# A change to a kernel

A Trainium2 kernel in raw Bass for eight cores. Each change is traced through the code before it is run; then its result is given, and at the end why.

## The inputs

From the reference program:

~~~python
D_MODEL = 1024
BATCH = 8
SEQ = 4096
DEPTH = 2
N_EVEN = (DEPTH + 1) // 2
N_ODD = DEPTH // 2
RMS_EPS = 1e-5
LN_EPS = 1e-5
D_FF = 4 * D_MODEL
GM_WIDTH = D_MODEL
GM_GROUPS = 8
GM_CH = GM_WIDTH // GM_GROUPS
GM_CHUNK = 128
SSM_D_INNER = D_MODEL
SSM_HEADDIM = 64
SSM_HEADS = SSM_D_INNER // SSM_HEADDIM
SSM_GROUPS = 4
SSM_STATE = 128
SSM_CONV = 4
SSD_CHUNK = 128
SSM_CONV_DIM = SSM_D_INNER + 2 * SSM_GROUPS * SSM_STATE
IN_EVEN = 2 * GM_WIDTH + SSM_D_INNER + SSM_CONV_DIM + SSM_HEADS
MIX_EVEN = GM_WIDTH + SSM_D_INNER
ATTN_HEADS = 16
ATTN_KV_HEADS = 2
ATTN_HEAD_DIM = 64
ATTN_WINDOW = 128
ATTN_BLOCK = ATTN_WINDOW
QKV_DIM = (ATTN_HEADS + 2 * ATTN_KV_HEADS) * ATTN_HEAD_DIM
kernel_name = "hybrid_gmlp_ssd_swa_sinks"
def setup_inputs(seed: int = 0) -> dict:
    key = jax.random.key(seed)
    ks = jax.random.split(key, 24)
    nrm = jax.random.normal
    f32 = jnp.float32
    dt0 = jnp.exp(jax.random.uniform(ks[10], (N_EVEN, SSM_HEADS), f32, np.log(1e-3), np.log(1e-1)))
    return {
        "x": nrm(ks[0], (BATCH, SEQ, D_MODEL), f32),
        "norm_mix_g": 1.0 + 0.02 * nrm(ks[1], (DEPTH, D_MODEL), f32),
        "norm_mlp_g": 1.0 + 0.02 * nrm(ks[2], (DEPTH, D_MODEL), f32),
        "final_norm_g": 1.0 + 0.02 * nrm(ks[3], (D_MODEL,), f32),
        "w_in_even": nrm(ks[4], (N_EVEN, D_MODEL, IN_EVEN), f32) * D_MODEL ** -0.5,
        "w_out_even": nrm(ks[5], (N_EVEN, MIX_EVEN, D_MODEL), f32) * MIX_EVEN ** -0.5,
        "gm_ln_g": 1.0 + 0.02 * nrm(ks[6], (N_EVEN, GM_WIDTH), f32),
        "gm_ln_b": 0.02 * nrm(ks[7], (N_EVEN, GM_WIDTH), f32),
        "gm_w_s": nrm(ks[8], (N_EVEN, GM_GROUPS, GM_CHUNK, GM_CHUNK), f32) * 0.5 * GM_CHUNK ** -0.5,
        "gm_b_s": 1.0 + 0.02 * nrm(ks[9], (N_EVEN, GM_GROUPS, GM_CHUNK), f32),
        "ssm_conv_w": nrm(ks[11], (N_EVEN, SSM_CONV, SSM_CONV_DIM), f32) * SSM_CONV ** -0.5,
        "ssm_conv_b": 0.02 * nrm(ks[12], (N_EVEN, SSM_CONV_DIM), f32),
        "ssm_dt_bias": dt0 + jnp.log(-jnp.expm1(-dt0)),
        "ssm_a_log": jnp.log(jax.random.uniform(ks[13], (N_EVEN, SSM_HEADS), f32, 1.0, 16.0)),
        "ssm_d": 1.0 + 0.1 * nrm(ks[14], (N_EVEN, SSM_HEADS), f32),
        "ssm_norm_g": 1.0 + 0.02 * nrm(ks[15], (N_EVEN, SSM_D_INNER), f32),
        "w_qkv": nrm(ks[16], (N_ODD, D_MODEL, QKV_DIM), f32) * D_MODEL ** -0.5,
        "b_qkv": 0.02 * nrm(ks[17], (N_ODD, QKV_DIM), f32),
        "w_o": nrm(ks[18], (N_ODD, ATTN_HEADS * ATTN_HEAD_DIM, D_MODEL), f32) * (ATTN_HEADS * ATTN_HEAD_DIM) ** -0.5,
        "b_o": 0.02 * nrm(ks[19], (N_ODD, D_MODEL), f32),
        "attn_sinks": 0.5 * nrm(ks[20], (N_ODD, ATTN_HEADS), f32),
        "w_up": nrm(ks[21], (DEPTH, D_MODEL, D_FF), f32) * D_MODEL ** -0.5,
        "w_down": nrm(ks[22], (DEPTH, D_FF, D_MODEL), f32) * D_FF ** -0.5,
    }
~~~

## The kernel

This version passes the check below. Parts that the changes do not touch are left out, as marked.

~~~python
import numpy as np
from contextlib import ExitStack
import concourse.bass as bass
import concourse.mybir as mybir
from concourse.bass_utils import run_bass_kernel_spmd
F32 = mybir.dt.float32
BF16 = mybir.dt.bfloat16
AF = mybir.ActivationFunctionType
ALU = mybir.AluOpType
AX = mybir.AxisListType
PP_GMIX0, PP_GMLP0, PP_GMIX1, PP_GMLP1 = 0, 8, 16, 24
PP_CONVW, PP_CONVB, PP_BQ, PP_BK, PP_NG, PP_LNG, PP_LNB = 32, 96, 112, 120, 121, 129, 137
NPP = 145
BC_GF, BC_BO, BC_BV, BC_DTB, BC_ALOG, BC_DSK, BC_SINK = 0, 1024, 2048, 2176, 2192, 2208, 2224
NBC = 2240
# ... lines 16 to 19 left out
NWM, NWD = 4, 2
# ... lines 21 to 24 left out
    def at(self, t, k=0):
        return self.sem, (t * self.per + k + 1) * self.unit
    def inc(self, t, k=0):
        assert self.given == t * self.per + k, (self.given, t, k)
        self.given += 1
        return self.sem, self.unit
# ... lines 31 to 41 left out
def plan():
    pts = []
    def add(name, side=0, first=(), last=()):
        pts.append([name, list(first), list(last), side])
    for oc in range(16):
        add("cv%d" % oc, 1 if oc >= 4 and oc not in (5, 8) else 0, [oc // 4] if oc % 4 == 0 else [], [oc // 4] if oc % 4 == 3 else [])
    for i in range(8):
        add("z%d" % i, 0, [M_Z + i // 4] if i % 4 == 0 else [], [M_Z + i // 4] if i % 4 == 3 else [])
    for i in range(8):
        add("u%d" % i, 0, [M_U + i // 4] if i % 4 == 0 else [], [M_U + i // 4] if i % 4 == 3 else [])
    for i in range(8):
        add("v%d" % i, 2 if i == 7 else 0, [M_V + i] if i < 2 else [], [M_V + i - 6] if i >= 6 else [])
    for g in range(8):
        add("gm%d" % g, 1 if g in (2, 5) else 0)
    for s in range(1, 5):
        for g in range(4):
            add("s%d%d" % (s, g), 0 if (s, g) in ((1, 0), (4, 3)) else 1)
    for tc in range(4):
        add("wo%d" % tc, 0, range(M_WOUT, M_WOUT + 4) if tc == 0 else [], range(M_WOUT, M_WOUT + 4) if tc == 3 else [])
    add("ab", 4)
# ... lines 62 to 68 stand in the diff
    for n in range(34):
        add("at%d" % n, 1 if n < 32 and n % 4 else 0)
    for i in range(5):
        add("tl%d" % i, 1 if i < 4 else 0, [M_WO, M_WO + 1] if i == 0 else [], [M_WO, M_WO + 1] if i == 3 else [])
# ... lines 73 to 97 left out
def build(NT=8):
    nc = bass.Bass("TRN2", target_bir_lowering=False)
    st = ExitStack()
    nidx = norm_order(NT)
# ... lines 102 to 105 left out
    def sig(name, per, unit=1):
        return Sig(nc, st, name, per, unit)
    x_d = dram("x", [4096, 1024], F32, "ExternalInput")
    out_d = dram("out", [4096, 1024], F32, "ExternalOutput")
    w_in_d = dram("w_in", [1024, 5136], F32, "ExternalInput")
# ... lines 111 to 116 left out
    bc_d = dram("bc", [1, NBC], F32, "ExternalInput")
# ... lines 118 to 132 left out
    blk_m = [cut(w_in_d[:, c:c + 512]) for c in (3072, 3584, 4096, 4608, 2048, 2560, 0, 512, 1024, 1536)]
# ... lines 134 to 154 left out
    gains = sb("gains", [128, 40], F32)
    bc = sb("bc_sb", [128, 1, NBC], F32)
    ident_bf = sb("ident_bf", [128, 128], BF16)
    triu_f = sb("triu_f", [128, 128], F32)
# ... lines 159 to 162 left out
    gmWT = sb("gmWT", [128, 8, 128], BF16)
    gmR = sb("gmR", [128, 8, 128], F32)
    wdt = sb("wdt", [128, 8, 16], BF16)
    identD = sb("identD", [128, 16, 128], BF16)
# ... lines 167 to 174 left out
    vtok = sb("vtok", [128, 5, 128], BF16)
# ... lines 176 to 182 left out
    junk = sb("junk", [128, 1024], BF16)
    K = 1024
    SCR_BYTES = 60 * K
    scr = sb("scr", [128, SCR_BYTES // 2], BF16)
    def sview(off, shape, dt):
        n = 1
        for s in shape:
            n *= s
        nb = n * (4 if dt == F32 else 2)
        assert off % 4 == 0 and off + nb <= SCR_BYTES, (off, nb)
        v = scr[:, off // 2:(off + nb) // 2]
        if dt == F32:
            v = v.bitcast(F32)
        if len(shape) == 2:
            return v.rearrange("p (a b) -> p a b", b=shape[1])
        if len(shape) == 3:
            return v.rearrange("p (a b c) -> p a b c", b=shape[1], c=shape[2])
        return v
    guT = sview(0, [8, 512], BF16)
    xcT = sview(8 * K, [16, 512], BF16)
    wT = [sview(8 * K + i * 4 * K, [16, 128], BF16) for i in range(2)]
    xtok = sview(24 * K, [4, 1024], BF16)
    mixB = sview(24 * K, [4, 8, 128], BF16)
    Btok = sview(32 * K, [4, 512], BF16)
    sz = sview(36 * K, [4, 1024], BF16)
    vn = sview(44 * K, [4, 1024], BF16)
    t1 = [sview(44 * K + i * 4 * K, [1024], F32) for i in range(2)]
    gv = sview(52 * K, [2, 1024], F32)
    Eb = [yTm[:, 4 + 2 * i:6 + 2 * i, :].rearrange("p a b -> p (a b)").bitcast(F32) for i in range(2)]
    aR = sview(56 * K, [512], F32)
    acc = [sview(52 * K + i * 2 * K, [512], F32) for i in range(4)]
    xw = [yTm[:, 2 * i:2 * i + 2, :].rearrange("p a b -> p (a b)") for i in range(2)]
    qT = sview(0, [8, 512], BF16)
    aoT = sview(8 * K, [4, 8, 128], BF16)
    Pb = [sview(16 * K + i * K, [2, 256], BF16) for i in range(2)]
    PT = [sview(18 * K + i * K, [4, 128], BF16) for i in range(2)]
    attn = [sview(20 * K + i * 2 * K, [1024], BF16) for i in range(2)]
# ... lines 220 to 229 stand in the diff
    def bank16(b):
        return pairs[b // 2][:].bitcast(BF16)[:, (b % 2) * 1024:(b % 2 + 1) * 1024]
    def ppc(c):
        return pp[:, c:c + 1]
    def bcv(c, n):
        return bc[:, 0, c:c + n]
    def hs(a):
# ... lines 237 to 243 stand in the diff
    d_cast = [sig("d_cast%d" % i, 1, 16) for i in range(NWD)]
    d_fill = [sig("d_fill%d" % i, 1, 16) for i in range(NWD)]
    d_kept = [sig("d_kept%d" % i, 1, 16) for i in range(NWD)]
    x_in = [sig("x_in%d" % i, 2, 16) for i in range(2)]
    h_in = sig("h_in", 1, 16)
    o_out = [sig("o_out%d" % i, 1, 16) for i in range(4)]
    set_pool = sig("set_pool", 1)
    set_dve = sig("set_dve", 1)
    set_act = sig("set_act", 1)
    gm_tr = sig("gm_tr", 1)
    gm_wt = sig("gm_wt", 1)
    gm_rs = sig("gm_rs", 1)
    gm_r = sig("gm_r", 1)
# ... lines 257 to 263 left out
    v_nyt = sig("v_nyt", 1)
# ... lines 265 to 337 left out
    def view_m(t, b):
        return ring_m[(t * NBM + b) % NWM][:, 0:8 * cols_m[b]].rearrange("p (k c) -> p k c", c=cols_m[b])
    def view_d(t, b):
        return ring_d[(t * NBD + b) % NWD][:].rearrange("p (k c) -> p k c", c=512)
    def ready_m(t, b):
# ... lines 343 to 345 left out
        if t == 0:
            return m_cast[i % NWM].at(i // NWM)
        return m_fill[i % NWM].at(i // NWM - len(range(i % NWM, NBM, NWM)))
# ... lines 349 to 376 left out
    def hidden_free(t, u, L):
        q, r = divmod(u, 16)
# ... lines 379 to 397 stand in the diff
                sp.dma_start(out=out_d[t * 512 + c * 128:t * 512 + (c + 1) * 128, :], in_=h[t % 2][:, c, :]).then_inc(*o_out[c].inc(t))
        def keep_m(b):
            sp.wait_ge(*ready_m(0, b))
            n = 8 * cols_m[b]
            sp.dma_start(out=wscr_m[b, :, 0:n], in_=ring_m[b % NWM][:, 0:n]).then_inc(*m_kept[b % NWM].inc(b // NWM))
        def keep_d(b):
            sp.wait_ge(*ready_d(0, b))
            sp.dma_start(out=wscr_d[b], in_=ring_d[b % NWD][:]).then_inc(*d_kept[b % NWD].inc(b // NWD))
        def refill_m(t, b):
            i = t * NBM + b + NWM
            t2, b2 = divmod(i, NBM)
            if 0 < t2 < NT:
                sp.wait_ge(*m_kept[b2 % NWM].at(b2 // NWM))
                if t == 0:
                    sp.wait_ge(*m_kept[b % NWM].at(b // NWM))
                sp.wait_ge(*used_m(t, b))
                n = 8 * cols_m[b2]
                sp.dma_start(out=ring_m[i % NWM][:, 0:n], in_=wscr_m[b2, :, 0:n]).then_inc(*m_fill[i % NWM].inc(i // NWM - len(range(i % NWM, NBM, NWM))))
        def refill_d(t, b):
            i = t * NBD + b + NWD
            t2, b2 = divmod(i, NBD)
            if 0 < t2 < NT:
                sp.wait_ge(*d_kept[b2 % NWD].at(b2 // NWD))
                if t == 0:
                    sp.wait_ge(*d_kept[b % NWD].at(b // NWD))
                sp.wait_ge(*used_d(t, b))
                sp.dma_start(out=ring_d[i % NWD][:], in_=wscr_d[b2]).then_inc(*d_fill[i % NWD].inc(i // NWD - len(range(i % NWD, NBD, NWD))))
        def side(t, u):
            b = mlp_unit(u)[1]
            if t == 0 and NT > 1 and u == mlp_first_unit(b):
# ... lines 428 to 438 stand in the diff
                    for b in FIRST[name]:
                        keep_m(b)
                for b in LAST[name]:
                    refill_m(t, b)
                if t:
# ... lines 444 to 450 stand in the diff
                        load_x(t + 1, 1 + int(name[2:]) // 8)
                if name == "tl4":
                    if t:
                        store_out(t - 1)
                    if t + 1 < NT:
                        load_h(t + 1)
        for u in range(64):
            side(NT - 1, u)
        store_out(NT - 1)
# ... lines 460 to 467 stand in the diff
        pool.memset(mhalf[:], -0.5)
        pool.memset(sel[:], 0.0)
        pool.memset(dtA3[:], 0.0)
        pool.memset(maskf, 0.0).then_inc(*set_pool.inc(0))
        pool.wait_ge(*set_pool.at(0))
        pool.affine_select(out=ident_f, in_=ident_f, pattern=[[-1, 128]], compare_op=ALU.is_equal, fill=0.0, base=0, channel_multiplier=1)
        pool.affine_select(out=triu_f[:], in_=triu_f[:], pattern=[[1, 128]], compare_op=ALU.is_ge, fill=0.0, base=0, channel_multiplier=-1)
        pool.affine_select(out=mnegf, in_=mnegf, pattern=[[1, 128]], compare_op=ALU.is_ge, fill=NEG, base=0, channel_multiplier=-1)
# ... lines 476 to 482 stand in the diff
        pool.memset(maskb0[:, 0:128], NEG)
        pool.memset(prevT[:], 0.0)
        pool.memset(prev_bf[:], 0.0)
# ... lines 486 to 493 stand in the diff
                pool.wait_ge(*m_kept[b % NWM].at(b // NWM - 1))
            pool.dma_start(out=view_m(0, b), in_=blk_m[b]).then_inc(*m_cast[b % NWM].inc(b // NWM))
# ... lines 496 to 501 left out
        def pt(t, name):
            if t == 0:
                for b in LAST[name]:
                    if b + NWM < NBM:
                        cast_m(b + NWM)
                if name == "tl0":
                    for b in range(NWD):
                        cast_d(b)
            if t:
                for u in SIDE[name]:
                    side(t - 1, u)
                if name == "tl4":
                    final(t - 1, 3)
# ... lines 515 to 520 left out
        def rsqrt(out, in_, n, eps):
            pool.tensor_scalar(out=in_, in0=in_, scalar1=eps, scalar2=None, op0=ALU.add).then_inc(*g_eps.inc(g_eps.given))
            pool.wait_ge(*g_eps.at(g_eps.given - 1))
            return pool.tensor_tensor(out=out, in0=in_, in1=mhalf[:, 0:n], op=ALU.pow)
        def norm_r(q, t, c):
            i = nidx[q, t, c]
            pool.wait_ge(*a_nsq.at(i))
            rsqrt(nrs[:, i % 4:i % 4 + 1], nss[:, i % 4:i % 4 + 1], 1, 1024.0 * EPS).then_inc(*g_nrs.inc(i))
# ... lines 529 to 534 left out
        for c in range(4):
            norm_r("a", 0, c)
        for t in range(NT):
            for name in NAMES:
                if name[0] == "v" and int(name[1]) % 2:
                    tc = int(name[1]) // 2
                    pool.wait_ge(*v_mv.at(t, tc))
# ... lines 542 to 549 stand in the diff
                    pool.wait_ge(*a_u.at(t, g))
                    pool.tensor_tensor(out=guT[:, g, :], in0=acc[g % 2], in1=guT[:, g, :], op=ALU.mult).then_inc(*g_gm.inc(t, g))
                elif name[0] == "s":
                    tc, g = int(name[1]) - 1, int(name[2])
                    if g == 0:
# ... lines 555 to 560 left out
                        pool.tensor_tensor(out=hs(xw[tc % 2]), in0=hs(xtok[:, tc, :]), in1=bc16(dts[:, 9, tc * 16:(tc + 1) * 16]), op=ALU.mult).then_inc(*g_xw.inc(t, tc))
                    if g == 1:
# ... lines 563 to 567 left out
                        pool.tensor_tensor(out=hs(prevT[:]), in0=hs(prevT[:]), in1=bc16(dts[:, 8, tc * 16:(tc + 1) * 16]), op=ALU.mult).then_inc(*g_pm.inc(t, tc))
                    if g == 3:
                        pool.wait_ge(*v_pa.at(t, tc))
                        pool.wait_ge(*p_z.at(t, tc))
# ... lines 572 to 579 stand in the diff
                elif name[:2] == "at" and int(name[2:]) % 8 == 4:
                    if t + 1 < NT:
                        norm_r("a", t + 1, int(name[2:]) // 8)
                elif name[:2] == "tl" and name != "tl0":
                    norm_r("d", t, int(name[2]) - 1)
                if name == "tl0":
                    pool.wait_ge(*p_pv.at(t, 31))
                    pool.tensor_copy(out=kT[:, 0:128], in_=kT[:, 512:640]).then_inc(*g_kv.inc(t, 0))
                    pool.tensor_copy(out=vtok[:, 0, :], in_=vtok[:, 4, :]).then_inc(*g_kv.inc(t, 1))
                pt(t, name)
        for u in range(64):
            side(NT - 1, u)
# ... lines 592 to 603 stand in the diff
            if free:
                pe.wait_ge(*free)
            if i >= 2:
                pe.wait_ge(*v_nyt.at(i - 2))
            for j in range(8):
                m = pe.transpose(out=bank16(3 if q == "a" else 4 + i % 2)[:, j * 128:(j + 1) * 128], in_=ys[i % 2][:, j * 128:(j + 1) * 128], identity=ident_bf[:])
            m.then_inc(*p_nt.inc(i))
        def unit(t, u, L):
            q, blk, what = mlp_unit(u)
            r = u % 16
            if L:
# ... lines 615 to 617 left out
                elif t:
                    pe.wait_ge(*added(t - 1, 62 + u, 1))
                elif u == 0:
                    pe.wait_ge(*gm_r.at(7))
            else:
                w, ready, bk = view_m(t, M_MLP + blk), ready_m(t, M_MLP + blk), bank(u % 4)
# ... lines 624 to 627 left out
            if u == 0:
                pe.wait_ge(*v_nyt.at(nidx["d" if L else "b", t, 3]))
# ... lines 630 to 637 left out
        def pt(t, name):
            if t:
# ... lines 640 to 646 stand in the diff
                if oc % 4 == 0:
                    pe.wait_ge(*ready_m(t, M_XBC + oc // 4))
                if oc == 0:
                    pe.wait_ge(*v_nyt.at(nidx["a", t, 3]))
# ... lines 651 to 653 left out
                elif t:
                    pe.wait_ge(*v_wp.at(t - 1, 4 + oc))
# ... lines 656 to 666 stand in the diff
                    m.then_inc(*p_dt.inc(t))
                if t and oc == 1:
                    norm_t("d", t - 1, 3)
                pt(t, "cv%d" % oc)
            for i in range(8):
                n, tc = divmod(i, 4)
                w = view_m(t, M_Z + n)
# ... lines 674 to 685 left out
                if i < 4:
# ... lines 687 to 690 left out
                    for j in range(8):
                        m = pe.transpose(out=bank16(4 + i % 2)[:, j * 128:(j + 1) * 128], in_=xcT[:, j, cs], identity=ident_bf[:])
                    m.then_inc(*p_xt.inc(t, i))
                elif i < 6:
                    pe.wait_ge(*a_xc.at(t, 11))
                    pe.wait_ge(*a_xt.at(t, i - 2))
                    for c in range(2):
                        cs = slice((2 * (i - 4) + c) * 128, (2 * (i - 4) + c + 1) * 128)
# ... lines 699 to 704 stand in the diff
                if i % 4 == 0:
                    pe.wait_ge(*ready_m(t, M_U + i // 4))
# ... lines 707 to 710 left out
                if i == 4:
                    pe.wait_ge(*v_dt.at(t, 5))
                    pe.wait_ge(*a_bt.at(t, 1))
                    for tc in range(4):
                        pe.matmul(bank(4)[:, tc * 16:(tc + 1) * 16], lhsT=triu_f[:], rhs=dtA3[:, tc, 0:16], start=True, stop=True)
                    for tc in range(4):
                        m = pe.matmul(bank(4)[:, 64 + tc * 16:64 + (tc + 1) * 16], lhsT=triu_f[:, 127:128].to_broadcast([128, 128]), rhs=dtA3[:, tc, 0:16], start=True, stop=True)
                    m.then_inc(*p_ac.inc(t, 0))
                    for tc in range(4):
                        m = pe.matmul(bank(5)[0:96, tc * 128:(tc + 1) * 128], lhsT=dtA3[:, tc, :], rhs=triu_f[:], start=True, stop=True)
                    m.then_inc(*p_ac.inc(t, 1))
                pt(t, "u%d" % i)
            for i in range(8):
                tc, n = divmod(i, 2)
                w = view_m(t, M_V + n)
# ... lines 726 to 807 left out
            for tc in range(4):
                for n in range(2):
# ... lines 810 to 816 left out
                    elif i == 2:
                        pe.wait_ge(*v_t.at(t, 10))
                    elif i >= 3:
                        pe.wait_ge(*v_wo.at(t, i - 3))
                    pe.wait_ge(*v_mb.at(t, tc))
                    for k in range(16):
                        w = view_m(t, M_WOUT + 2 * n + k // 8)
# ... lines 824 to 828 left out
                if tc:
                    norm_t("b", t, tc - 1, free=v_pa.at(t, 3))
                pt(t, "wo%d" % tc)
            pt(t, "ab")
# ... lines 833 to 842 stand in the diff
                if i % 4 == 0:
                    pe.wait_ge(*ready_m(t, M_QKV + i // 4))
                if i == 0:
                    pe.wait_ge(*v_nyt.at(nidx["c", t, 3]))
# ... lines 847 to 851 left out
            w = view_m(t, M_QKV + 2)
# ... lines 853 to 863 left out
            def heads_t(tc):
                pe.wait_ge(*v_at.at(t, tc))
                pe.wait_ge(*v_pt.at(t, 8 * tc + 9 if tc < 3 else 31))
                for j in range(8):
                    m = pe.transpose(out=bank16(3)[:, j * 128:(j + 1) * 128], in_=attn[tc % 2][:, j * 128:(j + 1) * 128], identity=ident_bf[:])
# ... lines 869 to 871 left out
            for n in range(34):
                if n < 32:
                    tc, hd, e = heads(n)
# ... lines 875 to 883 left out
                if n >= 2:
                    i = n - 2
                    tc, hd, e = heads(i)
                    pe.wait_ge(*v_pt.at(t, i))
                    if i % 8 == 0:
                        pe.wait_ge(*(v_at.at(t, tc - 1) if tc else v_nyt.at(nidx["c", t, 3])))
# ... lines 890 to 893 left out
                if 0 <= n - 1 < 32:
# ... lines 895 to 902 left out
                    if i % 8 == 7 and t + 1 < NT:
                        pe.wait_ge(*v_nyt.at(nidx["a", t + 1, i // 8]))
                    for e in range(2):
                        for hf in range(2):
                            m = pe.transpose(out=bank16(2 + i % 2)[:, (2 * e + hf) * 128:(2 * e + hf + 1) * 128], in_=Pb[i % 2][:, e, hf * 128:(hf + 1) * 128], identity=ident_bf[:])
# ... lines 908 to 910 left out
                if n % 8 == 7 and t + 1 < NT:
                    norm_t("a", t + 1, n // 8, free=v_pt.at(t, n - 2))
                pt(t, "at%d" % n)
            for i in range(5):
                if i < 4:
                    for n in range(2):
                        if i == 0:
                            pe.wait_ge(*ready_m(t, M_WO + n))
                        w = view_m(t, M_WO + n)
# ... lines 920 to 923 left out
                        elif x < 4:
# ... lines 925 to 932 left out
                if i >= 2:
                    norm_t("d", t, i - 2, free=v_at.at(t, 3))
                pt(t, "tl%d" % i)
        norm_t("d", NT - 1, 3)
        for u in range(64):
            unit(NT - 1, u, 1)
    def scalar_program(act):
        act.wait_ge(*c_in[1].at(0))
        act.activation(out=aneg[:], in_=bcv(BC_ALOG, 16), func=AF.Exp).then_inc(*set_act.inc(0))
# ... lines 942 to 949 stand in the diff
            if i >= 2:
                act.wait_ge(*p_nt.at(i - 2))
            act.activation(out=ys[i % 2][:], in_=src, func=AF.Square, accum_out=nss[:, i % 4:i % 4 + 1]).then_inc(*a_nsq.inc(i))
        def unit(t, u, L):
# ... lines 954 to 963 left out
            elif L and q == 3 and what[2] == 1:
# ... lines 965 to 968 left out
                act.activation(out=junk[:], in_=h[t % 2][:, tc, :], func=AF.Square, accum_out=fst[:, tc, 0:1]).then_inc(*a_fs.inc(t, tc))
        late = []
        def pt(t, name):
            if t:
                for u in late + SIDE[name][:-1]:
                    unit(t - 1, u, 1)
# ... lines 975 to 983 stand in the diff
                if oc >= 4:
                    act.wait_ge(*a_xc.at(t, oc - 4))
                act.activation(out=acc[oc % 4], in_=bank(oc % 4), func=AF.Identity, bias=ppc(PP_CONVB + oc), scale=ppc(PP_CONVW + 48 + oc)).then_inc(*a_cv.inc(t, oc))
# ... lines 987 to 998 left out
            for i in range(8):
# ... lines 1000 to 1005 left out
                elif i < 6:
                    act.wait_ge(*p_bt.at(t, i - 4))
                    act.activation(out=Btok[:, 2 * (i - 4):2 * (i - 4) + 2, :], in_=bank16(4 + i % 2).rearrange("p (c n) -> p c n", n=512), func=AF.Copy).then_inc(*a_bt.inc(t, i - 4))
# ... lines 1009 to 1014 stand in the diff
                    act.activation(out=dts[:, 3, :], in_=dts[:, 2, :], func=AF.Ln, bias=1.0).then_inc(*a_dt.inc(t, 1))
# ... lines 1016 to 1077 left out
            for u in range(64):
                unit(t, u, 0)
# ... lines 1080 to 1087 stand in the diff
                pt(t, "q%d" % i)
            act.wait_ge(*p_q.at(t, 8))
            if t:
                act.wait_ge(*g_kv.at(t - 1, 0))
            act.activation(out=kT[:, 128:640], in_=bank(0), func=AF.Identity, bias=ppc(PP_BK)).then_inc(*a_q.inc(t, 8))
            pt(t, "kv")
            for n in range(34):
                if n < 32:
                    tc, hd, _ = heads(n)
# ... lines 1097 to 1100 left out
                    for i in range(2):
                        act.activation(out=Pb[n % 2][:, i, :], in_=bank(n % 2)[:, i * 256:(i + 1) * 256], func=AF.Exp, bias=sl[:, 1, hd + i:hd + i + 1], scale=0.125, accum_out=sl[:, 2, hd + i:hd + i + 1]).then_inc(*a_p.inc(t, 2 * n + i))
# ... lines 1103 to 1120 left out
        for u in late + list(range(64)):
            unit(NT - 1, u, 1)
# ... lines 1123 to 1154 stand in the diff
            i = nidx[q, t, c]
            dve.wait_ge(*p_nt.at(i))
            yT = yTd if q == "d" else yTm
            dve.tensor_copy(out=yT[:, :, c * 128:(c + 1) * 128], in_=bank16(3 if q == "a" else 4 + i % 2).rearrange("p (j t) -> p j t", t=128)).then_inc(*v_nyt.inc(i))
        def scale(w, base, s):
            for k in range(8):
                v = dve.tensor_scalar(out=w[:, k, :], in0=w[:, k, :], scalar1=gains[:, base + k:base + k + 1], scalar2=None, op0=ALU.mult)
            v.then_inc(*s)
        def scale_m(b):
            dve.wait_ge(*m_cast[b % NWM].at(b // NWM))
            scale(view_m(0, b), gain_m[b], m_scaled.inc(SCALE_M.index(b)))
# ... lines 1166 to 1168 left out
        def final(t, tc):
            dve.wait_ge(*g_fr.at(t, tc))
            dve.scalar_tensor_tensor(out=h[t % 2][:, tc, :], in0=h[t % 2][:, tc, :], scalar=fst[:, tc, 1:2], in1=bcv(BC_GF, 1024), op0=ALU.mult, op1=ALU.mult).then_inc(*v_fo.inc(t, tc))
        def unit(t, u, L):
# ... lines 1173 to 1184 left out
            else:
# ... lines 1186 to 1188 left out
                dve.tensor_tensor(out=hv, in0=bk, in1=hv, op=ALU.add).then_inc(*v_mu[L].inc(t, 8 * q + r - 8 if L else u))
# ... lines 1190 to 1192 left out
        def pt(t, name):
            if t == 0:
                for b in SCALE_AT.get(name, ()):
                    scale_m(b)
            if t == 1 and name == "cv0":
                scale_d(0)
            if t:
                for u in late + SIDE[name][:-1]:
                    unit(t - 1, u, 1)
                late[:] = SIDE[name][-1:]
                if name == "tl4":
                    final(t - 1, 3)
        for c in range(4):
            norm_y("a", 0, c)
            if c:
                norm_e("a", 0, c - 1)
        norm_e("a", 0, 3)
        pt(0, "start")
        for t in range(NT):
            for oc in range(16):
# ... lines 1213 to 1216 left out
                dve.tensor_tensor(out=a_[:, 0:3], in0=a_[:, 0:3], in1=corr[:, oc, :], op=ALU.add).then_inc(*v_cv.inc(t, 4 * oc))
                dve.tensor_copy(out=tails[:, oc, :], in_=bk[:, 509:512]).then_inc(*v_tl.inc(t, oc))
# ... lines 1219 to 1228 stand in the diff
                    norm_e("d", t - 1, 3)
                pt(t, "cv%d" % oc)
            for i in range(8):
                def tap(k, n):
                    return pp[:, PP_CONVW + 16 * k:PP_CONVW + 16 * (k + 1)].unsqueeze(2).to_broadcast([128, 16, n])
                if i == 0:
                    dve.wait_ge(*v_tl.at(t, 15))
                    dve.wait_ge(*v_cv.at(t, 60))
                    dve.tensor_tensor(out=corr[:], in0=tails[:], in1=tap(0, 3), op=ALU.mult).then_inc(*v_co.inc(t, 0))
                    dve.tensor_tensor(out=corr1[:, :, 0:2], in0=tails[:, :, 1:3], in1=tap(1, 2), op=ALU.mult).then_inc(*v_co.inc(t, 1))
                if i == 1:
                    dve.wait_ge(*v_co.at(t, 1))
                    dve.tensor_tensor(out=corr[:, :, 0:2], in0=corr[:, :, 0:2], in1=corr1[:, :, 0:2], op=ALU.add).then_inc(*v_co.inc(t, 2))
                    dve.tensor_tensor(out=corr1[:, :, 2:3], in0=tails[:, :, 2:3], in1=tap(2, 1), op=ALU.mult).then_inc(*v_co.inc(t, 3))
# ... lines 1243 to 1248 stand in the diff
                    dve.wait_ge(*a_dt.at(t, 1))
                    dve.scalar_tensor_tensor(out=dts[:, 4, :], in0=dts[:, 0, :], scalar=0.0, in1=dts[:, 3, :], op0=ALU.max, op1=ALU.add).then_inc(*v_dt.inc(t, 2))
                    dve.wait_ge(*v_dt.at(t, 2))
                    for r in range(3):
                        dve.tensor_tensor(out=dtA3[:, :, 32 * r:32 * r + 16], in0=dts[:, 4, :].rearrange("p (c h) -> p c h", h=16), in1=aneg[:].unsqueeze(1).to_broadcast([128, 4, 16]), op=ALU.mult).then_inc(*v_dt.inc(t, 3 + r))
# ... lines 1254 to 1272 left out
            def layernorm(tc):
                s = lnst[:, tc % 2, :]
                dve.wait_ge(*g_ri.at(t, tc))
                dve.tensor_scalar(out=vn[:, tc, :], in0=gv[:, tc % 2, :], scalar1=s[:, 12:13], scalar2=s[:, 14:15], op0=ALU.subtract, op1=ALU.mult).then_inc(*v_ln.inc(t, tc))
# ... lines 1277 to 1288 left out
            def weights(tc, g):
# ... lines 1290 to 1293 left out
                dve.tensor_tensor(out=wT[tc % 2][:, 4 * g:4 * g + 4, :], in0=Eb[g % 2].rearrange("p (h l) -> p h l", l=128), in1=bank(0)[:, g * 128:(g + 1) * 128].unsqueeze(1).to_broadcast([128, 4, 128]), op=ALU.mult).then_inc(*v_wt.inc(t, 4 * tc + g))
# ... lines 1295 to 1297 left out
            for g in range(8):
# ... lines 1299 to 1301 left out
                dve.scalar_tensor_tensor(out=acc[g % 2].rearrange("p (c t) -> p c t", t=128), in0=bank(4 + g % 2).rearrange("p (c t) -> p c t", t=128), scalar=ppc(PP_LNG + g), in1=gmR[:, g, :].unsqueeze(1).to_broadcast([128, 4, 128]), op0=ALU.mult, op1=ALU.add).then_inc(*v_gm.inc(t, g))
                if g == 0:
                    dve.wait_ge(*a_dt.at(t, 3))
                    dve.tensor_tensor(out=dts[:, 9, :], in0=dts[:, 9, :], in1=dts[:, 4, :], op=ALU.mult).then_inc(*v_dt.inc(t, 7))
# ... lines 1306 to 1308 left out
            for s in range(1, 5):
                tc = s - 1
                y_ = t1[tc % 2]
                for g in range(4):
                    if s < 4:
                        weights(s, g)
                    if g == 1:
# ... lines 1316 to 1319 left out
                        dve.tensor_tensor(out=hs(y_), in0=hs(pairs[2][:]), in1=bc16(dts[:, 7, tc * 16:(tc + 1) * 16]), op=ALU.mult).then_inc(*v_t.inc(t, 3 * tc))
                    if g == 2:
                        dve.wait_ge(*v_t.at(t, 3 * tc))
                        dve.wait_ge(*p_y.at(t, tc))
                        dve.tensor_tensor(out=y_, in0=pairs[1][:], in1=y_, op=ALU.add).then_inc(*v_t.inc(t, 3 * tc + 1))
                        dve.wait_ge(*v_t.at(t, 3 * tc + 1))
                        dve.tensor_tensor(out=y_, in0=y_, in1=sz[:, tc, :], op=ALU.mult).then_inc(*v_t.inc(t, 3 * tc + 2))
                    if g == 3:
                        dve.wait_ge(*p_s.at(t, tc))
                        dve.wait_ge(*g_pm.at(t, tc))
                        dve.tensor_tensor(out=prevT[:], in0=pairs[2][:], in1=prevT[:], op=ALU.add).then_inc(*v_pa.inc(t, tc))
# ... lines 1331 to 1337 stand in the diff
                for n in range(2):
                    dve.wait_ge(*p_wo.at(t, 2 * tc + n))
                    hv = h[t % 2][:, tc, n * 512:(n + 1) * 512]
                    dve.tensor_tensor(out=hv, in0=bank((0, 1, 3)[(2 * tc + n) % 3]), in1=hv, op=ALU.add).then_inc(*v_wo.inc(t, 2 * tc + n))
                    if tc == 1 and n == 1:
                        mixed(3)
                if tc:
                    norm_e("b", t, tc - 1)
                pt(t, "wo%d" % tc)
            norm_y("b", t, 3)
            pt(t, "ab")
# ... lines 1349 to 1363 stand in the diff
            dve.wait_ge(*p_q.at(t, 9))
            if t:
                dve.wait_ge(*g_kv.at(t - 1, 1))
            dve.tensor_tensor(out=vtok[:, 1:5, :], in0=bank(1).rearrange("p (c d) -> p c d", d=128), in1=bcv(BC_BV, 128).unsqueeze(1).to_broadcast([128, 4, 128]), op=ALU.add).then_inc(*v_v.inc(t))
            pt(t, "kv")
            for n in range(34):
                if n < 32:
                    tc, hd, _ = heads(n)
                    sl = ast[:, tc % 2]
                    dve.wait_ge(*p_sc.at(t, n))
                    dve.tensor_reduce(out=sl[:, 0, hd:hd + 2], in_=bank(n % 2).rearrange("p (e s) -> p e s", s=256), axis=AX.X, op=ALU.max).then_inc(*v_mx.inc(t, n))
                    dve.wait_ge(*v_mx.at(t, n))
                    dve.scalar_tensor_tensor(out=sl[:, 1, hd:hd + 2], in0=sl[:, 0, hd:hd + 2], scalar=-0.125, in1=negsink[:, hd:hd + 2], op0=ALU.mult, op1=ALU.min).then_inc(*v_nm.inc(t, n))
                if n >= 8 and n % 8 == 0:
                    tc = n // 8 - 1
                    dve.wait_ge(*v_nm.at(t, n - 1))
                    dve.tensor_tensor(out=ast[:, tc % 2, 3, :], in0=bcv(BC_SINK, 16), in1=ast[:, tc % 2, 1, :], op=ALU.add).then_inc(*v_sk.inc(t, tc))
# ... lines 1381 to 1386 left out
                if n >= 9 and n % 8 == 1:
# ... lines 1388 to 1391 left out
                    dve.tensor_tensor(out=sl[:, 5, :], in0=sl[:, 4, :], in1=sl[:, 2, :], op=ALU.add).then_inc(*v_sm.inc(t, tc))
# ... lines 1393 to 1398 left out
                    dve.tensor_tensor(out=hs(attn[tc % 2]), in0=hs(pairs[2][:]), in1=bc16(sl[:, 5, :]), op=ALU.mult).then_inc(*v_at.inc(t, tc))
# ... lines 1400 to 1404 left out
            for i in range(5):
                if i < 4:
                    for n in range(2):
# ... lines 1408 to 1411 left out
                        dve.tensor_tensor(out=hv, in0=bank((2 * i + n) % 4), in1=hv, op=ALU.add).then_inc(*v_wp.inc(t, 2 * i + n))
# ... lines 1413 to 1431 left out
def _host_inputs(inp):
# ... lines 1433 to 1445 left out
    bc = np.concatenate([
# ... lines 1447 to 1468 left out
~~~

## The check

Each version is built for the chip and then run in the instruction-level simulator with its race detector on. The run must end, and the outputs must be finite and agree with the reference within bounds. A version can fail by a data race, a semaphore race, a deadlock, NaN or inf, wrong values, a read of memory that it has not written, or a refusal by the build. The simulator fills memory that was never written with NaN and refuses most reads of bytes that still belong to an earlier tile.

## Change 1, to the kernel above

~~~diff
--- before.py
+++ after.py
@@ -62,7 +62,8 @@
     for u in range(64):
         b = mlp_unit(u)[1]
         add("b%d" % u, 0, [M_MLP + b] if u == mlp_first_unit(b) else [], [M_MLP + b] if u == mlp_last_unit(b) else [])
-    add("bc", 4)
+    add("bc", 2)
+    add("bd", 2)
     for i in range(8):
         add("q%d" % i, 0, [M_QKV + i // 4] if i % 4 == 0 else [], [M_QKV + i // 4] if i % 4 == 3 else [])
     add("kv", 0, [M_QKV + 2], [M_QKV + 2])
@@ -220,10 +221,10 @@
     xs = [sview(44 * K + i * 4 * K, [1024], F32) for i in range(2)]
     gmw_ld = sview(0, [8, 128], F32)
     bs_f = sview(4 * K, [1024], F32)
-    wdt_f = sview(8 * K, [8, 16], F32)
-    maskf = sview(9 * K, [256], F32)
-    ident_f = sview(10 * K, [128], F32)
-    mnegf = sview(11 * K, [128], F32)
+    wdt_f = sview(44 * K, [8, 16], F32)
+    maskf = sview(45 * K, [256], F32)
+    ident_f = sview(46 * K, [128], F32)
+    mnegf = sview(47 * K, [128], F32)
     pairs = [st.enter_context(nc.psum_tensor("ps%d" % i, [128, 1024], F32)) for i in range(4)]
     def bank(b):
         return pairs[b // 2][:, (b % 2) * 512:(b % 2 + 1) * 512]
@@ -237,7 +238,8 @@
         return a.rearrange("p (h d) -> p h d", d=64)
     def bc16(a):
         return a.unsqueeze(2).to_broadcast([128, 16, 64])
-    c_in = [sig("c_in%d" % i, 1, 16) for i in range(5)]
+    c_in = [sig("c_in%d" % i, 1, 16) for i in range(6)]
+    x0_in = [sig("x0_in%d" % i, 1, 16) for i in range(4)]
     m_cast = [sig("m_cast%d" % i, 1, 16) for i in range(NWM)]
     m_fill = [sig("m_fill%d" % i, 1, 16) for i in range(NWM)]
     m_kept = [sig("m_kept%d" % i, 1, 16) for i in range(NWM)]
@@ -379,19 +381,22 @@
         return a_hid[L].at(t, 8 * q + r) if r < 8 else added(t, u, L)
     def sync_program(sp):
         sp.dma_start(out=pp[:], in_=pp_d[:, :]).then_inc(*c_in[0].inc(0))
-        sp.dma_start(out=bc[:], in_=bc_d.partition_broadcast(128)).then_inc(*c_in[1].inc(0))
+        sp.dma_start(out=bc[:, :, BC_BV:], in_=bc_d[:, BC_BV:].partition_broadcast(128)).then_inc(*c_in[1].inc(0))
+        for c in range(4):
+            sp.dma_start(out=h[0][:, c, :], in_=x_d[c * 128:(c + 1) * 128, :]).then_inc(*x0_in[c].inc(0))
+        sp.dma_start(out=wdt_f, in_=w_in_d[:, 5120:5136].rearrange("(kc p) c -> p kc c", p=128)).then_inc(*c_in[4].inc(0))
         sp.dma_start(out=gmw_ld, in_=gmw_d.rearrange("g t s -> t g s")).then_inc(*c_in[2].inc(0))
         sp.dma_start(out=bs_f.unsqueeze(1), in_=gmb_d.partition_broadcast(128)).then_inc(*c_in[3].inc(0))
-        sp.dma_start(out=wdt_f, in_=w_in_d[:, 5120:5136].rearrange("(kc p) c -> p kc c", p=128)).then_inc(*c_in[4].inc(0))
+        sp.dma_start(out=bc[:, :, 0:BC_BV], in_=bc_d[:, 0:BC_BV].partition_broadcast(128)).then_inc(*c_in[5].inc(0))
         def load_x(t, c):
             if c >= 2:
                 sp.wait_ge(*v_ny.at(nidx["a", t, c - 2]))
-            sp.dma_start(out=xs[c % 2], in_=x_d[t * 512 + c * 128:t * 512 + (c + 1) * 128, :]).then_inc(*x_in[c % 2].inc(t, c // 2))
+            sp.dma_start(out=xs[c % 2], in_=x_d[t * 512 + c * 128:t * 512 + (c + 1) * 128, :]).then_inc(*x_in[c % 2].inc(t - 1, c // 2))
         def load_h(t):
             if t >= 2:
                 for c in range(4):
                     sp.wait_ge(*o_out[c].at(t - 2))
-            sp.dma_start(out=h[t % 2][:], in_=x_d[t * 512:(t + 1) * 512, :].rearrange("(c p) d -> p c d", p=128)).then_inc(*h_in.inc(t))
+            sp.dma_start(out=h[t % 2][:], in_=x_d[t * 512:(t + 1) * 512, :].rearrange("(c p) d -> p c d", p=128)).then_inc(*h_in.inc(t - 1))
         def store_out(t):
             for c in range(4):
                 sp.wait_ge(*v_fo.at(t, c))
@@ -428,11 +433,6 @@
                 keep_d(b)
             if u == mlp_last_unit(b):
                 refill_d(t, b)
-        load_x(0, 0)
-        load_x(0, 1)
-        load_h(0)
-        load_x(0, 2)
-        load_x(0, 3)
         for t in range(NT):
             for name in NAMES:
                 if t == 0 and NT > 1:
@@ -444,7 +444,7 @@
                     for u in SIDE[name]:
                         side(t - 1, u)
                 if t + 1 < NT:
-                    if name == "bc":
+                    if name == "bd":
                         load_x(t + 1, 0)
                         load_x(t + 1, 1)
                     if name in ("at8", "at16"):
@@ -460,8 +460,7 @@
         for c in range(4):
             sp.wait_ge(*o_out[c].at(NT - 1))
     def pool_program(pool):
-        for b in range(NWM):
-            pool.dma_start(out=view_m(0, b), in_=blk_m[b]).then_inc(*m_cast[b].inc(0))
+        pool.dma_start(out=view_m(0, 0), in_=blk_m[0]).then_inc(*m_cast[0].inc(0))
         pool.memset(ident_f, 1.0)
         pool.memset(triu_f[:], 1.0)
         pool.memset(mnegf, 0.0)
@@ -476,7 +475,9 @@
         pool.affine_select(out=maskf[:, 0:128], in_=maskf[:, 0:128], pattern=[[1, 128]], compare_op=ALU.is_ge, fill=NEG, base=-1, channel_multiplier=-1)
         pool.affine_select(out=maskf[:, 128:256], in_=maskf[:, 128:256], pattern=[[-1, 128]], compare_op=ALU.is_ge, fill=NEG, base=0, channel_multiplier=1).then_inc(*set_pool.inc(1))
         pool.wait_ge(*set_pool.at(1))
-        pool.tensor_copy(out=ident_bf[:], in_=ident_f)
+        pool.tensor_copy(out=ident_bf[:], in_=ident_f).then_inc(*set_pool.inc(2))
+        for b in range(1, NWM):
+            pool.dma_start(out=view_m(0, b), in_=blk_m[b]).then_inc(*m_cast[b].inc(0))
         pool.tensor_copy(out=mneg[:], in_=mnegf)
         pool.tensor_copy(out=maskb[:], in_=maskf)
         pool.tensor_copy(out=maskb0[:, 128:256], in_=maskf[:, 128:256])
@@ -486,8 +487,7 @@
         pool.memset(corr[:], 0.0)
         pool.memset(junk[:, 0:128], 1.0)
         pool.memset(kT[:], 0.0)
-        pool.memset(vtok[:], 0.0).then_inc(*set_pool.inc(2))
-        pool.wait_ge(*set_pool.at(2))
+        pool.memset(vtok[:], 0.0).then_inc(*set_pool.inc(3))
         def cast_m(b):
             pool.wait_ge(*used_m(0, b - NWM))
             if NT > 1:
@@ -542,8 +542,8 @@
                     rsqrt(lnst[:, tc % 2, 14:15], lnst[:, tc % 2, 13:14], 1, EPS).then_inc(*g_ri.inc(t, tc))
                 elif name in ("wo1", "wo2", "wo3", "ab"):
                     norm_r("b", t, 3 if name == "ab" else int(name[2]) - 1)
-                elif name in ("b59", "b61", "b63"):
-                    norm_r("c", t, (int(name[1:]) - 59) // 2)
+                elif name in ("b60", "b62", "b63"):
+                    norm_r("c", t, int(name[1:]) // 2 - 30 if name != "b63" else 2)
                 elif name[0] == "g":
                     g = int(name[2:])
                     pool.wait_ge(*v_gm.at(t, g))
@@ -572,8 +572,10 @@
                         pool.tensor_copy(out=prev_bf[:], in_=prevT[:]).then_inc(*g_pb.inc(t, tc))
                 elif name == "wo0":
                     groups_r(t, 3)
-                elif name == "bc":
+                elif name == "bd":
                     norm_r("c", t, 3)
+                    if t == 0:
+                        pool.wait_ge(*c_in[5].at(0))
                     for c in range(4):
                         pool.wait_ge(*v_ny.at(nidx["c", t, c]))
                         pool.tensor_tensor(out=h[t % 2][:, c, :], in0=h[t % 2][:, c, :], in1=bcv(BC_BO, 1024), op=ALU.add).then_inc(*g_bo.inc(t, c))
@@ -592,12 +594,6 @@
         final(NT - 1, 3)
     def tensor_program(pe):
         pe.wait_ge(*set_pool.at(2))
-        pe.wait_ge(*c_in[2].at(0))
-        for g in range(8):
-            pe.transpose(out=bank(g)[:, 0:128], in_=gmw_ld[:, g, :], identity=ident_f).then_inc(*gm_tr.inc(g))
-        for g in range(8):
-            pe.wait_ge(*gm_wt.at(g))
-            pe.matmul(bank(g)[:, 0:128], lhsT=junk[:, 0:128], rhs=gmWT[:, g, :], start=True, stop=True).then_inc(*gm_rs.inc(g))
         def norm_t(q, t, c, free=None):
             i = nidx[q, t, c]
             pe.wait_ge(*v_ny.at(i))
@@ -640,7 +636,7 @@
                 for u in SIDE[name]:
                     unit(t - 1, u, 1)
         for c in range(4):
-            norm_t("a", 0, c, free=v_nyt.at(c - 1) if c else gm_r.at(7))
+            norm_t("a", 0, c, free=v_nyt.at(c - 1) if c else None)
         for t in range(NT):
             for oc in range(16):
                 w = view_m(t, M_XBC + oc // 4)
@@ -656,11 +652,12 @@
                 for k in range(8):
                     m = pe.matmul(bank(oc % 4), lhsT=w[:, k, (oc % 4) * 128:(oc % 4 + 1) * 128], rhs=yTm[:, k, :], start=k == 0, stop=k == 7)
                 m.then_inc(*p_in.inc(t, oc))
-                if oc == 4:
+                if oc == 10:
                     if t:
                         pe.wait_ge(*v_nyt.at(nidx["d", t - 1, 3]))
                     else:
                         pe.wait_ge(*set_dve.at(1))
+                        pe.wait_ge(*v_nyt.at(nidx["a", 0, 3]))
                     for tc in range(4):
                         for k in range(8):
                             m = pe.matmul(bank(5)[:, tc * 16:(tc + 1) * 16], lhsT=yTm[:, k, tc * 128:(tc + 1) * 128], rhs=wdt[:, k, :], start=k == 0, stop=k == 7)
@@ -699,6 +696,15 @@
                         for g in range(4):
                             m = pe.transpose(out=bank16(4 + i % 2)[:, (4 * c + g) * 128:(4 * c + g + 1) * 128], in_=xcT[:, 8 + g, cs], identity=ident_bf[:])
                     m.then_inc(*p_bt.inc(t, i - 4))
+                if t == 0 and i == 2:
+                    pe.wait_ge(*c_in[2].at(0))
+                    for g in range(8):
+                        pe.transpose(out=bank(6 + g // 4)[:, (g % 4) * 128:(g % 4 + 1) * 128], in_=gmw_ld[:, g, :], identity=ident_f).then_inc(*gm_tr.inc(g))
+                if t == 0 and i == 5:
+                    pe.wait_ge(*gm_wt.at(7))
+                    pe.wait_ge(*set_pool.at(3))
+                    for g in range(8):
+                        pe.matmul(bank(6 + g // 4)[:, (g % 4) * 128:(g % 4 + 1) * 128], lhsT=junk[:, 0:128], rhs=gmWT[:, g, :], start=True, stop=True).then_inc(*gm_rs.inc(g))
                 pt(t, "z%d" % i)
             for i in range(8):
                 w = view_m(t, M_U + i // 4)
@@ -833,10 +839,12 @@
             norm_t("b", t, 3)
             for u in range(64):
                 unit(t, u, 0)
-                if u in (59, 61, 63):
-                    norm_t("c", t, (u - 59) // 2)
+                if u in (61, 63):
+                    norm_t("c", t, (u - 61) // 2)
                 pt(t, "b%d" % u)
             pt(t, "bc")
+            norm_t("c", t, 2)
+            pt(t, "bd")
             norm_t("c", t, 3)
             for i in range(8):
                 w = view_m(t, M_QKV + i // 4)
@@ -942,8 +950,8 @@
         def norm_sq(q, t, c):
             i = nidx[q, t, c]
             if q == "a":
-                act.wait_ge(*x_in[c % 2].at(t, c // 2))
-                src = xs[c % 2]
+                act.wait_ge(*(x_in[c % 2].at(t - 1, c // 2) if t else x0_in[c].at(0)))
+                src = xs[c % 2] if t else h[0][:, c, :]
             else:
                 act.wait_ge(*(v_wo.at(t, 2 * c + 1) if q == "b" else v_mu[0].at(t, 57 + 2 * c) if q == "c" else v_wp.at(t, 2 * c + 1)))
                 src = h[t % 2][:, c, :]
@@ -975,9 +983,7 @@
                 late[:] = SIDE[name][-1:]
         for c in range(4):
             norm_sq("a", 0, c)
-        act.wait_ge(*set_pool.at(2))
-        act.wait_ge(*set_dve.at(1))
-        act.wait_ge(*gm_r.at(7))
+        act.wait_ge(*set_dve.at(0))
         for t in range(NT):
             def conv_in(oc):
                 act.wait_ge(*p_in.at(t, oc))
@@ -1009,6 +1015,8 @@
                 pt(t, "z%d" % i)
             for i in range(8):
                 if i == 0:
+                    if t == 0:
+                        act.wait_ge(*gm_r.at(7))
                     act.wait_ge(*v_dt.at(t, 1))
                     act.activation(out=dts[:, 2, :], in_=dts[:, 1, :], func=AF.Exp, scale=-1.0).then_inc(*a_dt.inc(t, 0))
                     act.wait_ge(*a_dt.at(t, 0))
@@ -1080,8 +1088,9 @@
                 if u in (59, 61, 63):
                     norm_sq("c", t, (u - 59) // 2)
                 pt(t, "b%d" % u)
+            pt(t, "bc")
             norm_sq("c", t, 3)
-            pt(t, "bc")
+            pt(t, "bd")
             for i in range(8):
                 act.wait_ge(*p_q.at(t, i))
                 act.activation(out=qT[:, i, :], in_=bank(i % 4), func=AF.Identity, bias=ppc(PP_BQ + i)).then_inc(*a_q.inc(t, i))
@@ -1123,32 +1132,20 @@
     def vector_program(dve):
         dve.wait_ge(*c_in[0].at(0))
         dve.wait_ge(*c_in[1].at(0))
-        dve.wait_ge(*c_in[4].at(0))
         dve.wait_ge(*set_act.at(0))
         dve.tensor_scalar(out=gains[:, 0:32], in0=pp[:, 0:32], scalar1=32.0, scalar2=None, op0=ALU.mult)
         dve.tensor_scalar(out=gains[:, 32:40], in0=pp[:, PP_NG:PP_NG + 8], scalar1=16.0, scalar2=None, op0=ALU.mult)
-        dve.tensor_scalar(out=bcv(BC_GF, 1024), in0=bcv(BC_GF, 1024), scalar1=32.0, scalar2=None, op0=ALU.mult)
         dve.tensor_scalar(out=negsink[:], in0=bcv(BC_SINK, 16), scalar1=-1.0, scalar2=None, op0=ALU.mult)
         dve.tensor_scalar(out=aneg[:], in0=aneg[:], scalar1=-1.0, scalar2=None, op0=ALU.mult).then_inc(*set_dve.inc(0))
         dve.wait_ge(*set_dve.at(0))
         dve.wait_ge(*set_pool.at(2))
         for i in range(3):
             dve.tensor_copy(out=sel[32 * i:32 * i + 16, :], in_=ident_f[32 * i:32 * i + 16, 32 * i:32 * i + 16])
-        for k in range(8):
-            dve.tensor_scalar(out=wdt[:, k, :], in0=wdt_f[:, k, :], scalar1=gains[:, k:k + 1], scalar2=None, op0=ALU.mult)
         for hd in range(16):
-            v = dve.tensor_scalar(out=identD[:, hd, :], in0=ident_f, scalar1=bcv(BC_DSK + hd, 1), scalar2=None, op0=ALU.mult)
-        v.then_inc(*set_dve.inc(1))
-        for g in range(8):
-            dve.wait_ge(*gm_tr.at(g))
-            dve.tensor_tensor(out=gmWT[:, g, :], in0=bank(g)[:, 0:128], in1=triu_f[:], op=ALU.mult).then_inc(*gm_wt.inc(g))
-        dve.wait_ge(*c_in[3].at(0))
-        for g in range(8):
-            dve.wait_ge(*gm_rs.at(g))
-            dve.scalar_tensor_tensor(out=gmR[:, g, :], in0=bank(g)[:, 0:128], scalar=ppc(PP_LNB + g), in1=bs_f[:, g * 128:(g + 1) * 128], op0=ALU.mult, op1=ALU.add).then_inc(*gm_r.inc(g))
+            dve.tensor_scalar(out=identD[:, hd, :], in0=ident_f, scalar1=bcv(BC_DSK + hd, 1), scalar2=None, op0=ALU.mult)
         def norm_y(q, t, c):
             i = nidx[q, t, c]
-            src = xs[c % 2] if q == "a" else h[t % 2][:, c, :]
+            src = xs[c % 2] if q == "a" and t else h[t % 2][:, c, :]
             dve.wait_ge(*g_nrs.at(i))
             dve.tensor_scalar(out=ys[i % 2][:], in0=src, scalar1=nrs[:, i % 4:i % 4 + 1], scalar2=None, op0=ALU.mult).then_inc(*v_ny.inc(i))
         def norm_e(q, t, c):
@@ -1219,10 +1216,15 @@
                 for i in range(1, 4):
                     dve.wait_ge(*v_cv.at(t, 4 * oc + i - 1))
                     dve.scalar_tensor_tensor(out=a_[:, i:512], in0=bk[:, 0:512 - i], scalar=ppc(PP_CONVW + (3 - i) * 16 + oc), in1=a_[:, i:512], op0=ALU.mult, op1=ALU.add).then_inc(*v_cv.inc(t, 4 * oc + i))
-                if oc == 6:
+                if t == 0 and oc == 8:
+                    dve.wait_ge(*c_in[4].at(0))
+                    for k in range(8):
+                        v = dve.tensor_scalar(out=wdt[:, k, :], in0=wdt_f[:, k, :], scalar1=gains[:, k:k + 1], scalar2=None, op0=ALU.mult)
+                    v.then_inc(*set_dve.inc(1))
+                if oc == 12:
                     dve.wait_ge(*p_dt.at(t))
                     dve.tensor_tensor(out=dts[:, 0, :].rearrange("p (c h) -> p c h", h=16), in0=bank(5)[:, 0:64].rearrange("p (c h) -> p c h", h=16), in1=bcv(BC_DTB, 16).unsqueeze(1).to_broadcast([128, 4, 16]), op=ALU.add).then_inc(*v_dt.inc(t, 0))
-                if oc == 7:
+                if oc == 13:
                     dve.wait_ge(*v_dt.at(t, 0))
                     dve.scalar_tensor_tensor(out=dts[:, 1, :], in0=dts[:, 0, :], scalar=-1.0, in1=dts[:, 0, :], op0=ALU.mult, op1=ALU.max).then_inc(*v_dt.inc(t, 1))
                 if t and oc == 0:
@@ -1243,6 +1245,17 @@
                 if i == 2:
                     dve.wait_ge(*v_co.at(t, 3))
                     dve.tensor_tensor(out=corr[:, :, 0:1], in0=corr[:, :, 0:1], in1=corr1[:, :, 2:3], op=ALU.add).then_inc(*v_co.inc(t, 4))
+                if t == 0 and i == 3:
+                    for g in range(8):
+                        dve.wait_ge(*gm_tr.at(g))
+                        dve.tensor_tensor(out=gmWT[:, g, :], in0=bank(6 + g // 4)[:, (g % 4) * 128:(g % 4 + 1) * 128], in1=triu_f[:], op=ALU.mult).then_inc(*gm_wt.inc(g))
+                if t == 0 and i == 6:
+                    dve.wait_ge(*c_in[3].at(0))
+                    for g in range(8):
+                        dve.wait_ge(*gm_rs.at(g))
+                        dve.scalar_tensor_tensor(out=gmR[:, g, :], in0=bank(6 + g // 4)[:, (g % 4) * 128:(g % 4 + 1) * 128], scalar=ppc(PP_LNB + g), in1=bs_f[:, g * 128:(g + 1) * 128], op0=ALU.mult, op1=ALU.add).then_inc(*gm_r.inc(g))
+                    dve.wait_ge(*c_in[5].at(0))
+                    dve.tensor_scalar(out=bcv(BC_GF, 1024), in0=bcv(BC_GF, 1024), scalar1=32.0, scalar2=None, op0=ALU.mult)
                 pt(t, "z%d" % i)
             for i in range(8):
                 if i == 0:
@@ -1331,7 +1344,8 @@
                         if tc:
                             mixed(tc - 1)
                     pt(t, "s%d%d" % (s, g))
-            dve.wait_ge(*h_in.at(t))
+            if t:
+                dve.wait_ge(*h_in.at(t - 1))
             for tc in range(4):
                 if tc:
                     norm_y("b", t, tc - 1)
@@ -1349,15 +1363,17 @@
             norm_e("b", t, 3)
             for u in range(64):
                 unit(t, u, 0)
-                if u in (59, 61, 63):
-                    c = (u - 59) // 2
-                    norm_y("c", t, c)
-                    if c:
-                        norm_e("c", t, c - 1)
+                if u in (60, 62):
+                    norm_y("c", t, u // 2 - 30)
+                if u == 62:
+                    norm_e("c", t, 0)
                 pt(t, "b%d" % u)
+            norm_y("c", t, 2)
+            norm_e("c", t, 1)
+            pt(t, "bc")
+            norm_y("c", t, 3)
             norm_e("c", t, 2)
-            norm_y("c", t, 3)
-            pt(t, "bc")
+            pt(t, "bd")
             norm_e("c", t, 3)
             for i in range(8):
                 pt(t, "q%d" % i)
~~~

### Trace

1. Diff inventory, in order.
- Plan: "bc" (side 4) becomes "bc" (2) plus "bd" (2).
- Setup views: `wdt_f`, `maskf`, `ident_f`, `mnegf` move from 8K-11.5K to 44K-47.5K of `scr`.
- Signals: `c_in` has 6; new `x0_in` has 4.
- SP: `bc` is split in two loads; `h[0]` is loaded per chunk; `x_in` and `h_in` are indexed by t-1; the t=0 `load_x`/`load_h` go; `load_x` moves to "bd".
- Pool: casts 1-3 are delayed; `set_pool` gains index 3 and the Pool self-wait goes; c norms move to b60, b62, b63, bd; a `c_in[5]` wait is added.
- PE: gm transposes and row sums move to z2 and z5, banks 6 and 7; dt matmuls move from oc 4 to oc 10; c transposes move.
- ACT: norm source is `h[0]` at t=0; start waits shrink to `set_dve.at(0)`; `gm_r.at(7)` is awaited at u0.
- DVE: `wdt` scaling at oc 8; dt reads at oc 12 and 13; gm work at z3 and z6; GF scaling at z6; `h_in` only for t>0; c norms move.

2. Side units: 4 becomes 2+2, so the total stays 64. Every engine program has a `pt` for both names: PE, ACT and DVE print both, while SP and Pool loop over NAMES.

3. Scratch. `wdt_f` is 8*16*4 = 512 B at 44K, `maskf` 1024 B at 45K, `ident_f` 512 B at 46K, `mnegf` 512 B at 47K. Do later views hit them early? `sz` ends at 44K, `acc` starts at 52K, and `xcT` spans 8K-24K, which explains the move. `vn` covers 44K-52K and is written by DVE in the v phase. By then DVE has passed `gm_tr.at(7)`, the last PE read of `ident_f`, and `gm_rs`, which follows PE's `set_pool.at(3)` and so Pool's mask copies. `gmw_ld` and `bs_f` lie under `guT`; ACT's u-phase waits `gm_r.at(7)` first. Space is ordered.

4. Split `bc`. Columns 2048-2239 hold BV, DTB, ALOG, DSK and SINK and arrive under `c_in[1]`; ACT's Exp and DVE's setup use only those. GF and BO arrive under `c_in[5]`; DVE waits at z6 and Pool waits before its BO add. No early read appears.

5. `x_in` at t=1, c=0: the producer gives inc(0,0) and the consumer waits at(0,0). `h_in` at t=1 gives inc(0), awaited at(0). At t=0, ACT waits `x0_in[c].at(0)`, and DVE's `norm_y` waits `g_nrs`, which follows `a_nsq`. All four chunks are therefore landed before DVE adds to `h[0]` in wo. The counts agree.

6. Weakened `set_pool.at(2)`: it now precedes `corr`, `kT`, `vtok` and `junk`. Does DVE read `corr` at cv0 too soon? Pool issues these memsets before `norm_r("a", 0, c)`, and DVE's `norm_y` waits `g_nrs`. That rsqrt waits its own `g_eps`, which completes only when all eight Q7 cores have done their share, each core having finished its earlier shares. Hence `corr` is written. PE reads `junk` only after `set_pool.at(3)`. `identD` lost its own increment, but `set_dve.inc(1)` on a later DVE instruction follows it, and PE waits for that at oc 10.

7. dt move. PE at oc 10 waits `set_dve.at(1)`, given by DVE after oc 8's taps. Those taps need only PE's oc 8 output, so no cycle forms. DVE's oc 12 read waits `p_dt`, issued at oc 10. Bank 5 is then overwritten by z1's transpose; the waits there (lines 674-690) are left out, so whether they cover the read at oc 12 is open.

8. c norms. ACT squares c0 at u59 after `v_mu` 57; Pool b60, DVE u60, PE u61, DVE evacuation u62. c1: ACT 61, Pool 62, DVE 62, PE 63, evacuation after u63. c2: ACT 63 waits `p_nt` of c0 (PE at u61), Pool b63, DVE after the loop, PE after "bc". c3: ACT after "bc" waits `p_nt` of c1, given at u63, then Pool "bd". Each wait looks back to an earlier point of another program, so this does not hang.

9. gm transposes. Before, `bank(g)[:, 0:128]` gave each g its own bank. Now PE runs, without any wait between them:
`pe.transpose(out=bank(6 + g // 4)[:, (g % 4) * 128:...], ...).then_inc(*gm_tr.inc(g))`.
g=0..3 write bank 6 at columns 0, 128, 256 and 384; g=4..7 write bank 7. DVE at z3 does `dve.wait_ge(*gm_tr.at(g))` and reads the same bank. For g=0 the wait value is 1, satisfied when transpose 0 completes. Transposes 1, 2 and 3 into bank 6 may still be running. Is there another order between DVE's read for g=0 and PE's write for g=3? PE takes no wait in the loop, and DVE has no wait for a later PE signal between its z2 work and this read. None closes it. At g=4 the pattern repeats in bank 7 against transposes 5-7.

10. The Trainium skill's PSUM page states that TensorE writing and VectorE reading one bank and quadrant at once raises PSUM_COLLISION even at disjoint columns, and asks for guarding by bank × quadrant rather than address. Both accesses cover all 128 partitions, so every quadrant is shared.

11. Row sums at z5. PE first waits `gm_wt.at(7)`, so all DVE reads of the transposes are over. It then issues eight matmuls into banks 6, 6, 6, 6, 7, 7, 7, 7, each with `gm_rs.inc(g)`. DVE at z6 reads bank 6 after `gm_rs.at(0)`, value 1, while matmuls 1-3 still write bank 6. DVE has no work printed between z3 and z6 at t=0 besides the wait for `c_in[3]`, so it is likely already waiting and starts as soon as matmul 0 completes. The overlap is thus likely in time as well as unordered. The numbers themselves would be right by address: disjoint columns, each with `start=True` and a single matmul, so no accumulation is lost.

12. Are banks 6 and 7 otherwise free? At t=0 there are no L=1 units before u0 of that stream, and PE's L=1 first unit waits `gm_r.at(7)`. The remaining conflict is only inside the gm work.

13. Weighing. Scratch, split loads, counters and the reordered c norms all close. The fault met first is the z3 read of bank 6 for g=0, unordered with PE transposes 1-3 in that bank, followed by the same shape at z6. The forecast is that the detector reports a PSUM bank conflict between PE and DVE. The doubt is whether it compares banks or only byte ranges, which do not overlap here; by byte ranges alone the version would probably pass.

Verdict before the run: it fails with a data race (chance of passing: 30 in 100).

### Result

The version failed with a data race.

~~~text
PsumBankConflict: PSUM bank conflict (core 0): DVE READ(ps3) and the earlier PE WRITE(ps3) both use PSUM bank 6, partitions 0-31, and nothing orders them: the earlier instruction is PE instruction #244 and engine DVE is only synchronized with PE instructions through #241.
Prior Instruction I-343 :  PE Matmult out=[dt.float32@ps3_set+384:[[1024, 128], [1, 128]]] in=[dt.float32@scr_set+11776:[[15360, 128], [1, 128]], dt.float32@scr_set+384:[[15360, 128], [1, 128]]] start_tensor_calc=True stop_tensor_calc=True is_transpose=True tile_size=(128, 128) tile_position=(0, 0)  update:S[gm_tr]++1
Current Instruction I-31339 : DVE TensorTensor out=[dt.bfloat16@gmWT_set:[[1024, 128], [1, 128]]] in=[dt.float32@ps3_set:[[1024, 128], [1, 128]], dt.float32@triu_f_set:[[128, 128], [1, 128]]] op=AluOpType.mult  update:S[gm_wt]++1
~~~

## Trying a fix

Step 9 found it: DVE reads `ps3` offset 0 (g=0), synchronized through PE #241, while #244 writes offset 384 (g=3), also in bank 6. Step 11 gives the `gm_rs` twin. Each read must wait for its bank's last PE write, index `g // 4 * 4 + 3`.

~~~diff
--- before.py
+++ after.py
@@ -1248,10 +1248,10 @@
                 if t == 0 and i == 3:
                     for g in range(8):
-                        dve.wait_ge(*gm_tr.at(g))
+                        dve.wait_ge(*gm_tr.at(g // 4 * 4 + 3))
                         dve.tensor_tensor(out=gmWT[:, g, :], in0=bank(6 + g // 4)[:, (g % 4) * 128:(g % 4 + 1) * 128], in1=triu_f[:], op=ALU.mult).then_inc(*gm_wt.inc(g))
                 if t == 0 and i == 6:
                     dve.wait_ge(*c_in[3].at(0))
                     for g in range(8):
-                        dve.wait_ge(*gm_rs.at(g))
+                        dve.wait_ge(*gm_rs.at(g // 4 * 4 + 3))
                         dve.scalar_tensor_tensor(out=gmR[:, g, :], in0=bank(6 + g // 4)[:, (g % 4) * 128:(g % 4 + 1) * 128], scalar=ppc(PP_LNB + g), in1=bs_f[:, g * 128:(g + 1) * 128], op0=ALU.mult, op1=ALU.add).then_inc(*gm_r.inc(g))
                     dve.wait_ge(*c_in[5].at(0))
~~~

Reads of bank 6 now wait for count 4 and reads of bank 7 for count 8, in both loops. PE gives all eight counts without waiting inside either loop, so no cycle is added and no total changes. The risk is a second fault hidden so far, chiefly the bank 5 reuse at z1, whose waits are left out. That is likely covered, so a pass is favoured. Chance of passing: 82 in 100.

The patched version passed the check.

The run confirms that both loops pass the check with counts 4 and 8, though the patched version was not run on a chip. The patch cures the reported fault. It gives up only the overlap of DVE reads with later PE writes in the same bank; bank 6 reads may still overlap bank 7 writes. The `gm_rs` hunk was not tested alone. For bank 5, the forecast guessed at left-out waits.

## Why change 1 failed

The deciding rule, in the message and on the Trainium skill's PSUM page, is protection by bank and quadrant, not by address.

In the passing kernel each block had its own bank, `bank(g)[:, 0:128]`, so `gm_tr.at(g)` covered the only transpose into the bank being read. The `gm_rs` waits sufficed in the same way.

On a chip, accesses that overlap in time would do harm: that page reports `PSUM_COLLISION`, status 1004 and mostly wrong reads, even at disjoint columns.

The trace in hindsight. The forecast before the first run was right. Step 9 decided it, with step 10 supplying the rule.

Step 11's second fault, the row sums, is real in the printed lines, but the failing run stopped earlier and did not report it. The patched version closes it with the second hunk. Its "likely already waiting" is a guess, since `SCALE_AT` is left out.

Step 7 left bank 5 open on left-out lines, and step 12's "only inside the gm work" also rests on unprinted bank uses. The run of the patched version shows no simulator failure there.

Step 13's doubt is settled: the detector compares bank and partitions, not byte ranges alone.

To carry over. When blocks that each had a PSUM bank are packed several to a bank, check that every access by another engine is ordered against each TensorE write into that bank and quadrant, not only against its own block's write. Either the access waits for the write, as in the patch, or the write waits for the access.
